# A change to a kernel

A Trainium2 kernel in raw Bass. Each change is traced through the code before it is run; then its result is given, and at the end why.

## The inputs

From the reference program:

~~~python
D_MODEL = 1024
BATCH = 1
SEQ = 256
DEPTH = 2
N_MIXERS = 2
HEAD_DIM = 64
N_HEADS = D_MODEL // HEAD_DIM
N_KV = 4
GQA = N_HEADS // N_KV
ROT_DIM = HEAD_DIM // 4
ROPE_THETA = 500000.0
NORM_EPS = 1e-6
Q_W = N_HEADS * HEAD_DIM
KV_W = N_KV * HEAD_DIM
CMP_LEN = 32
CMP_STRIDE = 16
CMP_HID = 4 * HEAD_DIM
SEL_BLOCK = 64
SEL_COUNT = 8
WINDOW = 256
NSA_Q_BLOCK = 32
NSA_IN = 2 * Q_W + 6 * KV_W + 3 * N_HEADS
MOBA_BLOCK = 256
MOBA_TOPK = 3
MOBA_Q_BLOCK = 8
MOBA_IN = 2 * Q_W + 2 * KV_W
N_A = (DEPTH + 1) // 2
N_B = DEPTH // 2
DEPTH_2 = 1
N_HEADS_A = 8
N_KV_A = 2
GROUP_A = N_HEADS_A // N_KV_A
N_HEADS_B = 8
WINDOW_2 = 128
WIN_BLOCK = 128
T5_BUCKETS = 32
T5_MAX_DIST = 128
GRID_W = 64
NA_ROWS = 8
NA_COLS = 16
PEER_HEADS = 8
PEER_KEYS = 128
N_EXPERTS = PEER_KEYS * PEER_KEYS
PEER_QDIM = 256
PEER_HALF = PEER_QDIM // 2
PEER_TOPK = 16
PEER_CHUNK = 128
EPS = 1e-6
NEG = -1e30
W_QA = N_HEADS_A * HEAD_DIM
W_KVA = N_KV_A * HEAD_DIM
W_B = N_HEADS_B * HEAD_DIM
def setup_inputs(seed=0):
    out = dict(first_inputs(seed))
    for name, value in second_inputs(seed + 1).items():
        if name != "x":
            out[name + "_2"] = value
    return out
def setup_inputs(seed=0):
    import zlib
    import numpy as np
    out = dict(_drawn_inputs(seed))
    spreads = {}
    factors = {'norm_g': 6.432,
     'ada_b': 2.982,
     'nsa_q_norm': 8.0,
     'nsa_k_norm': 8.0,
     'nsa_cmp_pe': 3.628,
     'nsa_cmp_b1': 8.0,
     'nsa_gate_b': 5.795,
     'moba_q_norm': 8.0,
     'moba_k_norm': 8.0,
     'norm1_g_2': 21.429,
     'sink_a_2': 8.0,
     'out_norm_a_2': 44.288,
     'out_norm_b_2': 36.448,
     'final_g_2': 8.618,
     'b_ada_2': 4.033,
     't5_table_2': 8.0,
     'rpb_b_2': 8.0,
     'norm2_g_2': 8.0,
     'w_query_2': 4.751,
     'sub_keys_2': 4.713,
     'u_experts_2': 5.243,
     'v_experts_2': 4.731}
    for name, (base, spread) in spreads.items():
        noise = np.random.default_rng([zlib.crc32(name.encode()), seed]).standard_normal(out[name].shape)
        drawn = base * np.exp(spread * noise) if base else spread * noise
        out[name] = __import__('jax').numpy.asarray(drawn.astype(out[name].dtype))
    for name, factor in factors.items():
        out[name] = (out[name] * factor).astype(out[name].dtype)
    return out
~~~

## The kernel

This version passes the check below. Parts that the changes do not touch are left out, as marked.

~~~python
from contextlib import ExitStack
import numpy as np
import concourse.bass as bass
from concourse import mybir
F32 = mybir.dt.float32
F32R = mybir.dt.float32r
I32 = mybir.dt.int32
U32 = mybir.dt.uint32
ALU = mybir.AluOpType
ACT = mybir.ActivationFunctionType
AX = mybir.AxisListType.X
P = 128
S = 256
NT = S // P
D = 1024
DC = D // P
HD = 64
NH = 16
NKV = 4
GQA = NH // NKV
ROT = HD // 4
HALF = ROT // 2
THETA = 500000.0
EPS = 1e-6
CMP_LEN, CMP_STRIDE = 32, 16
NCMP = (S - CMP_LEN) // CMP_STRIDE + 1
CPAD = 32
CMP_HID = 4 * HD
NPAIR = CMP_LEN * HD // P
NEG = -1e30
FLOOR = -1e29
# ... lines 32 to 42 stand in the diff
BLK = 4
COLS = [("c", 8), ("c_2", 8), ("norm_g", 16), ("ada_b", 48), ("b_ada_2", 48), ("norm1_g_2", 8), ("norm2_g_2", 8),
        ("out_norm_a_2", 4), ("out_norm_b_2", 4), ("nsa_cmp_b1", 4)]
ROWS = [("nsa_q_norm", HD), ("nsa_k_norm", 3 * HD), ("moba_q_norm", HD), ("moba_k_norm", HD), ("nsa_gate_b", 3 * NH),
        ("sink_a_2", HA)]
def offsets(table):
    at, out = 0, {}
    for name, n in table:
        out[name] = (at, at + n)
        at += n
    return out, at
COL_AT, NCOL = offsets(COLS)
# ... lines 55 to 83 left out
def build(nc, st, a, dbg):
    V, A, G, T, Y = (Line(nc, st, e, n) for e, n in (
        (nc.vector, "vec"), (nc.scalar, "act"), (nc.gpsimd, "pool"), (nc.tensor, "pe"), (nc.sync, "sp")))
    ve, ac, po, pe, sy = nc.vector, nc.scalar, nc.gpsimd, nc.tensor, nc.sync
    def sb(name, shape, dt=F32):
        return st.enter_context(nc.sbuf_tensor(name, shape, dt))
    arena = sb("arena", [P, ARENA])
    top = [0]
    def carve(shape, stack, dt=F32):
        n = int(np.prod(shape[1:]))
        at = top[0]
        top[0] = at + n
        assert top[0] <= ARENA, (top[0], ARENA)
        stack.callback(top.__setitem__, 0, at)
        view = arena[0:shape[0], at:at + n]
# ... lines 99 to 105 left out
    def load(dst, src, name, eng=None):
        return Load(nc, st, name).did((eng or sy).dma_start(dst, src))
# ... lines 108 to 111 left out
    banks = [Bank(st.enter_context(nc.psum_tensor(f"bank{i}", [P, 512], F32))) for i in range(8)]
    turn = {"proj": 0, "spare": 0}
    spare_pair = [2]
    def proj_bank():
        b = banks[turn["proj"] % 2]
        turn["proj"] += 1
        return b
    def spare_bank():
        b = banks[spare_pair[0] + turn["spare"] % 2]
        turn["spare"] += 1
# ... lines 122 to 132 left out
    causal = sb("causal", [P, S])
    cmp_mask = sb("cmp_mask", [P, NT, CPAD])
    iota_k = sb("iota_k", [P, P])
# ... lines 136 to 145 left out
    hkT = sb("hkT", [P, 3, S])
    layers = ExitStack()
    st.callback(layers.close)
    raw_all = sb("raw", [P, 4, D])
    ring = [raw_all[:].rearrange("p a n -> p (a n)")] + [carve([P, DC * WT], layers) for i in range(RING - 1)]
    hT = carve([P, DC, S], layers)
    def col(name, lo=0, hi=None):
        s, e = COL_AT[name]
        return cols[:, s + lo:(e if hi is None else s + hi)]
    def row(name, lo=0, hi=None):
        s, e = ROW_AT[name]
        return rows[:, s + lo:(e if hi is None else s + hi)]
# ... lines 158 to 160 left out
    m_rows = load(rows[:], a["rows"].broadcast_to([P, NROW]), "ld_rows", ac)
# ... lines 162 to 164 left out
    def stream(src, chunks, width):
# ... lines 166 to 169 left out
        return tile, slot_load[i].did(sy.dma_start(tile, src.rearrange("(c p) n -> p c n", p=P))), i
    m_z = G.did(po.memset(ident[:], 0.0))
    G.need(m_z)
    m_ident = G.did(po.affine_select(out=ident[:], in_=ident[:], compare_op=ALU.not_equal, fill=1.0, base=0,
                                     pattern=[[-1, P]], channel_multiplier=1))
    m_z = G.did(po.memset(causal[:], 0.0))
    m_p = G.did(po.memset(pow_half[:], -0.5))
    m_ones = G.did(po.memset(ones[:], 1.0))
    m_c0 = G.did(po.memset(cmp_mask[:], 0.0))
    G.need(m_z)
    m_causal = G.did(po.affine_select(out=causal[:, P:S], in_=causal[:, P:S], compare_op=ALU.is_ge, fill=NEG, base=0,
                                      pattern=[[-1, P]], channel_multiplier=1))
    G.need(m_c0)
    for t in range(NT):
        m = G.did(po.affine_select(out=cmp_mask[:, t, :], in_=cmp_mask[:, t, :], compare_op=ALU.is_ge, fill=NEG,
                                   base=t * P - (CMP_LEN - 1), pattern=[[-CMP_STRIDE, CPAD]], channel_multiplier=1))
    G.need(m)
    m_cmask = G.did(po.memset(cmp_mask[:, :, NCMP:CPAD], NEG))
    m_iota = G.did(po.iota(iota_k[:], [[1, P]], base=0, channel_multiplier=0, allow_small_or_imprecise_dtypes=True))
# ... lines 189 to 192 left out
    for j in range(HALF):
        m_f = G.did(po.memset(freq[:, j:j + 1], float(np.float32(THETA) ** np.float32(-2.0 * j / ROT))))
# ... lines 195 to 197 left out
    for t in range(NT + 1):
        m = V.did(ve.tensor_scalar(ang[:, 0, t, :], freq[:], posf[:, t:t + 1], None, ALU.mult))
# ... lines 200 to 209 left out
    m = V.did(ve.tensor_scalar(ang[:, 1], ang[:, 0], float(1.0 / two_pi), magic, ALU.mult, ALU.add))
    V.need(m)
    m = V.did(ve.tensor_scalar(ang[:, 1], ang[:, 1], -magic, None, ALU.add))
    for p in parts:
        V.need(m)
        m = V.did(ve.scalar_tensor_tensor(out=ang[:, 0], in0=ang[:, 1], scalar=-p, in1=ang[:, 0], op0=ALU.mult,
# ... lines 216 to 220 left out
    m = V.did(ve.scalar_tensor_tensor(out=ang[:, 2], in0=ang[:, 0], scalar=-1.0, in1=ang[:, 0], op0=ALU.mult,
# ... lines 222 to 230 left out
    m_rope = V.did(ve.tensor_scalar(sind[:, :, 0:HALF], sind[:, :, HALF:ROT], -1.0, None, ALU.mult))
# ... lines 232 to 246 left out
    def ask_chunks():
        while chunk_count["asked"] < min(len(chunk_order), chunk_count["used"] + CHUNKS):
            i, (l, j, c) = chunk_count["asked"] % CHUNKS, chunk_order[chunk_count["asked"]]
            src = a["ada_w"][l] if l < 2 else a["w_ada_2"]
            A.need(chunk_free[i])
            chunk_mark[i] = chunk_load[i].did(ac.dma_start(chunk_buf[i], src[c * P:(c + 1) * P, j * WT:(j + 1) * WT]))
            chunk_count["asked"] += 1
    def ada_steps(layer, j):
# ... lines 255 to 268 left out
        whole = (layer, j) in FIRST
        if whole:
            w, m_w, slot = stream(a["ada_w"][layer][:, j * WT:(j + 1) * WT], DC, WT)
        for c in range(DC):
            yield
            if whole:
                V.need(m_w)
                src = w[:, c, :]
            else:
# ... lines 278 to 280 left out
                src = chunk_buf[i]
            factor = silu_c[:, layer // 2, c:c + 1]
            if c == 0:
                V.need(m_silu, acc_read[k])
                m = V.did(ve.tensor_scalar(acc, src, factor, None, ALU.mult))
            else:
                V.need(m)
                m = V.did(ve.scalar_tensor_tensor(out=acc, in0=src, scalar=factor, in1=acc, op0=ALU.mult, op1=ALU.add))
            if whole:
                slot_free[slot] = m
# ... lines 291 to 295 left out
        def sum_partitions():
# ... lines 297 to 306 left out
            else:
# ... lines 308 to 312 left out
                b.free = A.did(ac.activation(gate_row[gate_of(layer, j)][:, half * 512:(half + 1) * 512], b.t[:], ACT.Copy))
# ... lines 314 to 325 left out
    current = []
# ... lines 327 to 341 left out
    def row_rstd(dst, src, width, marks, scratch):
        V.need(*marks)
        m = V.did(ve.tensor_tensor_reduce(out=scratch, in0=src, in1=src, scale=1.0, scalar=0.0, op0=ALU.mult,
                                          op1=ALU.add, accum_out=dst))
        V.need(m)
        m = V.did(ve.tensor_scalar(dst, dst, 1.0 / width, EPS, ALU.mult, ALU.add))
        G.need(m, m_pow)
        return G.did(po.tensor_tensor(dst, dst, pow_half[:, 0:1], ALU.pow))
    def to_columns(src, marks, put):
        out = []
        for half in range(2):
            b = spare_bank()
            T.need(b.free, m_ident, *marks)
            for i in range(4):
                c = 4 * half + i
                last = pe.transpose(b.t[:, i * P:(i + 1) * P], src[:, c * P:(c + 1) * P], ident[:])
# ... lines 358 to 360 left out
    def scaled_columns(t, factor, shift=None):
        def put(half, bank, m_t):
            e = A if half else V
            e.need(m_t)
            for i in range(4):
                c = 4 * half + i
                dst, src = hT[:, c, t * P:(t + 1) * P], bank[:, i * P:(i + 1) * P]
                add = None if shift is None else shift[:, c:c + 1]
                if half:
                    m = A.did(ac.activation(dst, src, ACT.Identity, scale=factor[:, c:c + 1],
                                            bias=0.0 if add is None else add))
                elif add is None:
                    m = V.did(ve.tensor_scalar(dst, src, factor[:, c:c + 1], None, ALU.mult))
                else:
                    m = V.did(ve.tensor_scalar(dst, src, factor[:, c:c + 1], add, ALU.mult, ALU.add))
# ... lines 376 to 379 left out
    def modulated(layer, norm, shift, scale):
        xn, m_xn = (probs_three[:, 0:D], scores_pair), [None] * NT
        def normalised(t):
            V.need(row_rstd(stat[:, t:t + 1], x[:, t, :], D, [x_mark[t]], xn[t]))
            m_xn[t] = V.did(ve.tensor_scalar(xn[t], x[:, t, :], stat[:, t:t + 1], None, ALU.mult))
        def turn_over(t):
            h_mark[t] = to_columns(xn[t], [m_xn[t]], scaled_columns(t, mod_a, ada[layer][:, shift:shift + DC]))
        def begin():
# ... lines 388 to 390 left out
            m_mod = V.did(ve.scalar_tensor_tensor(out=mod_a[:], in0=ada[layer][:, scale:scale + DC], scalar=1.0,
                                                  in1=norm, op0=ALU.add, op1=ALU.mult))
# ... lines 393 to 400 left out
    def project(src, width, use, tile=None):
        w, m_w, slot = tile or stream(src, DC, width)
        for t in range(NT):
# ... lines 404 to 408 left out
            slot_free[slot] = m = T.did(last)
# ... lines 410 to 412 left out
    def project_cols(src, width, use, tile=None):
        if h_mark[NT - 1] is None:
            run_later()
        w, m_w, slot = tile or stream(src, DC, width)
        for i in range(width // P):
            b = proj_bank()
            T.need(b.free, m_w, *[m for ms in h_mark for m in ms])
            for c in range(DC):
                last = pe.matmul(b.t[:, 0:S], w[:, c, i * P:(i + 1) * P], hT[:, c, :], start=c == 0, stop=c == DC - 1)
            slot_free[slot] = m = T.did(last)
            run_later()
            b.free = use(i, b.t[:, 0:S], m)
            trickle(3)
    hn = sb("head_ms", [P, NH])
    def head_norm(src, dst, n, g, tab, post, tmp, marks, g_heads=None):
        s3, d3, t3 = (v.rearrange("p (h d) -> p h d", d=HD) for v in (src, dst, tmp))
        np_ = src.shape[0]
        A.need(*marks)
        m = A.did(ac.activation(tmp, src, ACT.Square))
# ... lines 432 to 434 left out
        m = V.did(ve.tensor_scalar(hn[0:np_, 0:n], hn[0:np_, 0:n], 1.0 / HD, EPS, ALU.mult, ALU.add))
        G.need(m, m_pow)
        m = G.did(po.tensor_tensor(hn[0:np_, 0:n], hn[0:np_, 0:n], pow_half[0:np_, 0:n], ALU.pow))
        V.need(m)
        m_src = V.did(ve.tensor_tensor(d3, s3, hn[0:np_, 0:n].unsqueeze(2).broadcast_to([np_, n, HD]), ALU.mult))
        V.need(m_src, m_rows)
        m = V.did(ve.scalar_tensor_tensor(out=d3, in0=d3, scalar=post, in1=g[0:np_, :].unsqueeze(1).broadcast_to([np_, n, HD]),
                                          op0=ALU.mult, op1=ALU.mult))
        cc = cosd[0:np_, tab, :].unsqueeze(1).broadcast_to([np_, n, ROT])
        G.need(m, m_rope)
        s_lo = sind[0:np_, tab, 0:HALF].unsqueeze(1).broadcast_to([np_, n, HALF])
        s_hi = sind[0:np_, tab, HALF:ROT].unsqueeze(1).broadcast_to([np_, n, HALF])
        G.did(po.tensor_tensor(t3[:, :, ROT:ROT + HALF], d3[:, :, HALF:ROT], s_lo, ALU.mult))
        G.did(po.tensor_tensor(t3[:, :, ROT + HALF:2 * ROT], d3[:, :, 0:HALF], s_hi, ALU.mult))
        m = G.did(po.tensor_tensor(t3[:, :, 0:ROT], d3[:, :, 0:ROT], cc, ALU.mult))
        G.need(m)
        return m_src, G.did(po.tensor_tensor(d3[:, :, 0:ROT], t3[:, :, 0:ROT], t3[:, :, ROT:2 * ROT], ALU.add))
    def q_tile_use(qT, j, tab_g, bufs):
        def use(t, ps, m):
            qn, tmp = bufs[t]
            m_src, mq = head_norm(ps, qn[:], 8, tab_g, t, HD ** -0.5, tmp[:], [m])
            def turn_over():
# ... lines 457 to 461 left out
                b.free = A.did(ac.activation(qT[:, 4 * j:4 * j + 4, t * P:(t + 1) * P],
                                             b.t[:].rearrange("p (i n) -> p i n", i=4), ACT.Copy))
# ... lines 464 to 466 left out
    def kv_tile_use(kT, v_sb, g, bufs):
        def use(t, ps, m):
# ... lines 469 to 472 left out
            m_v = A.did(ac.activation(v_sb[:, t, :], ps[:, NKV * HD:2 * NKV * HD], ACT.Copy))
            G.need(mk)
            mk = G.did(po.tensor_copy(dup.rearrange("p (g u d) -> p g u d", g=NKV, u=2),
                                      kn[:, 0:NKV * HD].rearrange("p (g d) -> p g d", g=NKV).unsqueeze(2).broadcast_to(
                                          [P, NKV, 2, HD])))
            def turn_over():
# ... lines 479 to 483 left out
                b.free = A.did(ac.activation(kT[:, :, t * P:(t + 1) * P], b.t[:].rearrange("p (i n) -> p i n", i=NKV),
                                             ACT.Copy))
# ... lines 486 to 494 left out
    def add_outputs(head, n, v_dims, probs):
        c, half = head // 2, slice(HD * (head % 2), HD * (head % 2) + HD)
        key = (6 + c // 4, head % 2)
        out = banks[key[0]].t[half, (c % 4) * P:(c % 4 + n) * P].rearrange("p (h q) -> p h q", q=P)
        inst = pe.matmul(out, v_dims, probs, start=key not in opened, stop=True, skip_group_check=True)
        opened.add(key)
        return inst
    def attend(heads, branches, q_of, bias_of, first_of, causal_keys, marks, begin, done, sink=None):
# ... lines 503 to 518 left out
        def scores(u):
            t, w, hs, (k_of, _, _, _) = units[u]
            b = banks[2 + u % 2]
            T.need(b.free, *marks)
            for j, h in enumerate(hs):
# ... lines 524 to 526 left out
            for j, h in enumerate(hs):
# ... lines 528 to 538 left out
            for j, h in enumerate(hs):
# ... lines 540 to 546 left out
        def normalise(u):
# ... lines 548 to 555 left out
            else:
                V.need(V.did(ve.reciprocal(sc, rs)))
                V.need(V.did(ve.scalar_tensor_tensor(out=sc, in0=sc, scalar=1e30, in1=of_heads(gate[:, t, :], hs),
                                                     op0=ALU.min, op1=ALU.mult)))
            for j in range(len(hs)):
                part = soft["probs"][u % 3][:, j * w:(j + 1) * w]
                m_nm[u] = V.did(ve.tensor_scalar(part, part, sc[:, j:j + 1], None, ALU.mult))
        def turned(u):
            t, w, hs, _ = units[u]
            b = banks[4 + u % 2]
# ... lines 566 to 571 left out
            b.free = m_cp[u] = A.did(ac.activation(soft["probsT"][u % 2][:], b.t[:], ACT.Copy))
        def outputs(u):
            t, w, hs, (_, v_of, v_group, _) = units[u]
            if u == 0 or units[u - 1][0] != t:
                T.need(banks[6].free, banks[7].free)
# ... lines 577 to 588 left out
            if u + 1 == n or units[u + 1][0] != t:
                banks[6].free, banks[7].free = done(t, m)
# ... lines 591 to 604 left out
    def times_z(zT):
        def done(t, m):
            V.need(m)
            out = []
            for half in range(2):
                cs, ts = slice(4 * half, 4 * half + 4), slice(t * P, (t + 1) * P)
                out.append(V.did(ve.tensor_tensor(hT[:, cs, ts], banks[6 + half].t[:].rearrange("p (c q) -> p c q", c=4),
                                                  zT[:, cs, ts], ALU.mult)))
            oz_mark[t] = out
            return out
        return done
    def gated_out(w_src, layer, stack, begin_next, rstd=None):
# ... lines 617 to 620 left out
        for j in range(2):
            w, m_w, slot = stream(w_src[:, j * WT:(j + 1) * WT], DC, WT)
            for t in range(NT):
                row_of_gate, dst = gate_row[gate][:, j * 512:(j + 1) * 512], x[:, t, j * 512:(j + 1) * 512]
                for n, cs in enumerate(halves):
# ... lines 626 to 630 left out
                    slot_free[slot] = m = T.did(last)
                    V.need(m, *m_g, x_mark[t])
                    if rstd is None:
                        m = V.did(ve.tensor_tensor(tmp[t], b.t[:], row_of_gate, ALU.mult))
                    else:
                        m = V.did(ve.scalar_tensor_tensor(out=tmp[t], in0=b.t[:], scalar=rstd(t, n), in1=row_of_gate,
                                                          op0=ALU.mult, op1=ALU.mult))
                    b.free = gate_read[gate] = m
                    V.need(m)
                    x_mark[t] = V.did(ve.tensor_tensor(dst, dst, tmp[t], ALU.add))
                if j == 0:
                    trickle(4)
                elif t == 0:
# ... lines 644 to 651 left out
    def causal_bias(h, t, w):
        return causal[:, P:S] if w == P else causal[:]
    with ExitStack() as s0:
# ... lines 655 to 661 left out
        qT = carve([P, NH // 2, S], s0)
        kTs = [carve([P, NKV, S], s0) for i in range(2)]
# ... lines 664 to 666 left out
        zT = carve([P, DC, S], s0)
# ... lines 668 to 680 left out
        mz1 = G.did(po.memset(hid[:], 0.0))
        mz2 = G.did(po.memset(vbd[:], 0.0))
        def x2_use(i2):
            def use(blk, ps, m):
                V.need(m)
                for g2 in range(2):
                    src = ps[g2 * HD:(g2 + 1) * HD, :].rearrange("p (m u) -> p u m", u=2)
                    for par in range(2):
                        mm = V.did(ve.tensor_copy(x2[par * HD:(par + 1) * HD, 2 * blk + g2, :], src[:, par, :]))
# ... lines 690 to 692 left out
        def cmp_inputs(i):
            lo = NH * HD + i * NKV * HD
            project_cols(w_in[:, lo:lo + NKV * HD], NKV * HD, x2_use(i))
            V.need(V.last(), m_pe, xpe_read[0])
            for g in range(NKV):
                flat = x2[:, g, :]
                for c0 in (0, 8):
                    src = x2[:, g, c0:c0 + 8 * NCMP].rearrange("p (n c) -> p c n", c=8)
                    m = V.did(ve.tensor_tensor(xpe[:, c0:c0 + 8, g, :], src,
                                               pe_sb[:, i, c0:c0 + 8].unsqueeze(2).broadcast_to([P, 8, NCMP]), ALU.add))
            xpe_mark[0] = m
        def cmp_hidden(i):
            w1, m_w, slot = stream(a["nsa_cmp_w1"][i], NPAIR, CMP_HID)
# ... lines 706 to 711 left out
            slot_free[slot] = xpe_read[0] = m = T.did(last)
            A.need(m, mz1, m_cols)
            for hb in range(2):
                m = A.did(ac.activation(hid[:, hb, :, 0:NCMP],
                                        b.t[:, hb * 64:hb * 64 + NKV * NCMP].rearrange("p (g n) -> p g n", g=NKV),
                                        ACT.Gelu_apprx_tanh, bias=col("nsa_cmp_b1", 2 * i + hb, 2 * i + hb + 1)))
            b.free = hid_mark[0] = m
        cmp_mark = {}
        def cmp_outputs(i):
# ... lines 721 to 726 left out
            if i == 0:
# ... lines 728 to 730 left out
                mk = G.did(po.tensor_copy(kc_n[:, HD:2 * HD], kc_n[:, 0:HD]))
# ... lines 732 to 742 left out
        def keys_values(i):
            lo = NH * HD + (2 + 2 * i) * NKV * HD
            project(w_in[:, lo:lo + WT], WT,
# ... lines 746 to 748 left out
        lo = NH * HD + 6 * NKV * HD
# ... lines 750 to 764 left out
        project(w_in[:, lo:lo + 3 * NH], 3 * NH, gate_use)
# ... lines 766 to 773 left out
        def cmp_scores(t):
            T.need(banks[2].free, banks[3].free, cmp_mark["k"], *m_ready)
            for par in range(2):
                for g in range(NKV):
                    for r2 in range(2):
                        h = GQA * g + 2 * r2 + par
                        half = slice(HD * par, HD * par + HD)
                        last = pe.matmul(banks[2 + par].t[:, (NKV * r2 + g) * CPAD:(NKV * r2 + g + 1) * CPAD],
# ... lines 782 to 785 left out
            for par in range(2):
                m = V.did(ve.tensor_tensor(smc[:, par], banks[2 + par].t[:, 0:2 * NKV * CPAD].rearrange("p (h n) -> p h n", n=CPAD),
                                           cmp_mask[:, t, :].unsqueeze(1).broadcast_to([P, 2 * NKV, CPAD]), ALU.add))
                banks[2 + par].free = m
# ... lines 790 to 795 left out
            m = V.did(ve.tensor_tensor(sm3, sm3, red[:, 0, :].unsqueeze(2).broadcast_to([P, NH, CPAD]), ALU.subtract))
# ... lines 797 to 803 left out
            for par in range(2):
                r4 = red[:, 2, :].rearrange("p (a r g) -> p a r g", a=2, r=2)[:, par]
                g4 = gates[:, 0, t, :].rearrange("p (g r a) -> p a r g", a=2, r=2)[:, par]
                m = V.did(ve.tensor_tensor(r4, r4, g4, ALU.mult))
            V.need(m)
            cmp_probs[0] = V.did(ve.tensor_tensor(sm3, sm3, red[:, 2, :].unsqueeze(2).broadcast_to([P, NH, CPAD]), ALU.mult))
        def cmp_turned(t):
            T.need(cmp_probs[0], banks[4].free)
            for r in range(GQA):
                last = pe.transpose(banks[4].t[:, r * P:(r + 1) * P],
                                    smc[:, r % 2, NKV * (r // 2):NKV * (r // 2 + 1)].rearrange("p g n -> p (g n)"), ident[:])
            V.need(T.did(last))
            banks[4].free = cmp_copied[t] = V.did(ve.tensor_copy(cmp_pT[:, t], banks[4].t[:].rearrange("p (r q) -> p r q", r=GQA)))
# ... lines 817 to 828 left out
        for j in range(2):
            at = lo + 3 * NH + j * WT
            project_cols(w_in[:, at:at + WT], WT, z_cols(zT, j))
        run_later()
        half_of = lambda h: slice(HD * (h % 2), HD * (h % 2) + HD)
# ... lines 834 to 845 left out
    with ExitStack() as s1:
        w_in = a["moba_w_in"]
        qT = carve([P, NH // 2, S], s1)
        kT = carve([P, NKV, S], s1)
# ... lines 850 to 852 left out
        zT = carve([P, DC, S], s1)
# ... lines 854 to 872 left out
    with ExitStack() as s2:
        w_in = a["w_in_2"]
        bias_a = carve([P, HA, 3 * P], s2)
        bias_b = carve([P, NT, HB, S], s2)
        qT = carve([P, NH // 2, S], s2)
        kaT = carve([P, KVA, S], s2)
        kbT = carve([P, HB // 2, S], s2)
# ... lines 880 to 884 left out
        def q_use(first):
            def use(i, ps, m):
                A.need(m)
                return A.did(ac.activation(qT[:, first + i, :], ps, ACT.Copy, scale=HD ** -0.5))
# ... lines 889 to 899 left out
        def v_use(dst):
            def use(t, ps, m):
                V.need(m)
                return V.did(ve.tensor_copy(dst[:, t, :], ps))
            return use
        project(None, wk, v_use(va), (kv_w[:, :, wk:2 * wk], *kv_rest))
        at = wa + 2 * wk
        project_cols(w_in[:, at:at + WT], WT, q_use(HA // 2))
# ... lines 908 to 911 left out
        project_cols(w_in[:, at + WT:at + 2 * WT], WT, kb_use)
        project(w_in[:, at + 2 * WT:at + 3 * WT], WT, v_use(vb))
        V.need(m_rows)
        m_ns = V.did(ve.tensor_scalar(nsink[:], row("sink_a_2"), -1.0, None, ALU.mult))
# ... lines 916 to 922 left out
        def normed(t, m):
            A.need(m, squares_read[0])
            V.need(m)
            for half in range(2):
                bank, cs = banks[6 + half].t[:].rearrange("p (c q) -> p c q", c=4), slice(4 * half, 4 * half + 4)
                m_s = A.did(ac.activation(squares[:, cs, :], bank, ACT.Square))
                V.need(m_s)
                for c in range(4):
                    mv = V.did(ve.tensor_scalar(hT[:, 4 * half + c, t * P:(t + 1) * P], bank[:, c, :],
                                                norm_cols[:, 4 * half + c:4 * half + c + 1], None, ALU.mult))
                banks[6 + half].free = mv
            oz_mark[t] = [banks[6].free, banks[7].free]
            def sum_squares():
# ... lines 936 to 943 left out
                b.free = V.did(ve.tensor_scalar(rstds[:, t, :], b.t[:, 0:2], 1.0 / (HA * HD), EPS, ALU.mult, ALU.add))
                G.need(b.free, m_pow)
                V.need(G.did(po.tensor_tensor(rstds[:, t, :], rstds[:, t, :], pow_half[:, 0:2], ALU.pow)))
# ... lines 947 to 953 left out
               bias_of, lambda h: nsink[:, h:h + 1] if h < HA else 3e38, False, [*m_ready, m_ba, m_bb], lambda t: None,
               normed, sink=row("sink_a_2"))
        run_later()
        begin, finish = modulated(2, col("norm2_g_2"), 24, 32)
        gated_out(a["w_out_2"], 2, s2, begin, lambda t, half: rstds[:, t, half:half + 1])
        assert not fillers
        if "x3" in dbg:
            Y.need(*x_mark)
            stores.append(load(dbg["x3"].rearrange("(t p) d -> p t d", p=P), x[:], "st_x3"))
        finish()
        run_later()
        meet()
# ... lines 966 to 978 stand in the diff
        e.sem_inc(s, 2)
    mat = arena[:, 0:PK * S].rearrange("p (e t) -> p e t", e=PK)
# ... lines 981 to 994 stand in the diff
            for u, h in ((u_hi, h_hi), (u_hi, h_lo), (u_lo, h_hi)):
# ... lines 996 to 1010 stand in the diff
        ve.tensor_copy(a_hi[k][:], src).then_inc(s_link, 1)
        ve.wait_ge(s_link, b + 3)
        ve.tensor_tensor(a_lo[k][:], src, a_hi[k][:].bitcast(F32), ALU.subtract).then_inc(s_a, 1)
    def quad_load(b, slot):
        if not isinstance(b, int):
            sy.wait_ge(s_ulo, b - 1)
        sy.dma_start(raw_all[:, slot, :], a["u"][bass.ds(b, 1)].rearrange("o p n -> (o p) n")).then_inc(s_quad[slot], 16)
    def quad_split(b, turn, slot):
        ac.wait_ge(s_quad[slot], turn * 16 + 16)
        if not isinstance(b, int):
            ac.wait_ge(s_z, b - 1)
# ... lines 1022 to 1046 stand in the diff
        V.need(m_hh)
        m_hl = V.did(ve.tensor_tensor(h_lo[:], hT[:], h_hi[:].bitcast(F32), ALU.subtract))
        top[0] = max(top[0], FIRST_Z * S)
        qsT = carve([P, 2 * PH, S], s3)
        keysT = carve([P, 2 * PH, PK], s3)
        sc = carve([P, NT, 2 * PH, PK], s3)
        sc2 = carve([P, 2, PK], s3)
        top_v, top_f = (carve([P, NT, PH, 2, PTOP], s3) for _ in range(2))
        top_i = carve([P, NT, PH, 2, PTOP], s3, U32)
        cand, eq = (qsT[:, 8 * x:8 * x + 8, :].rearrange("p (h) (i j) -> p h i j", j=PTOP) for x in range(2))
        cand2 = carve([P, 2, PTOP * PTOP], s3)
        best = carve([P, PH, PTOP], s3)
# ... lines 1059 to 1065 left out
        def top16(src, work, vals, idx, marks):
            V.need(V.last(), *marks)
            m = V.did(ve.max(vals[:, 0:8], src))
            V.need(m)
            V.did(ve.max_index(idx[:, 0:8], vals[:, 0:8], src))
            m = V.did(ve.match_replace(work, vals[:, 0:8], src, -3.4e38))
# ... lines 1072 to 1076 left out
        def scores(j, m_q):
            for t in range(NT):
                b = banks[2 + t]
                T.need(b.free, m_q, m_keys)
                for i in range(4):
                    hh = 4 * j + i
                    last = pe.matmul(b.t[:, i * PK:(i + 1) * PK], qsT[:, hh, t * P:(t + 1) * P], keysT[:, hh, :],
# ... lines 1084 to 1087 left out
                b.free = m_sc = A.did(ac.activation(sc[:, t, 4 * j:4 * j + 4, :], b.t[:].rearrange("p (i n) -> p i n", i=4),
                                                    ACT.Copy))
# ... lines 1090 to 1092 left out
        for j in range(4):
            def use(i, ps, m, j=j):
                A.need(m)
                return A.did(ac.activation(qsT[:, 4 * j + i, :], ps, ACT.Copy))
            project_cols(a["w_query_2"][:, j * WT:(j + 1) * WT], WT, use)
            later.append(lambda j=j, m_q=A.last(): scores(j, m_q))
        Y.need(slot_free[0])
        for k in range(4):
            quad_load(k, k)
        run_later()
        for k in range(4):
            quad_split(k, 0, k)
        for e in (T, Y, A, G):
# ... lines 1106 to 1112 stand in the diff
            if ahead:
                if isinstance(b, int):
                    sy.wait_ge(s_ulo, b + 3)
                    ac.wait_ge(s_z, b + 3)
                quad_load(b + 4, k)
                quad_split(b + 4, i + 1, k)
        with nc.Fori(0, FIRST_Z // 4 - 1, engines=(mybir.EngineType.SP, mybir.EngineType.Activation, mybir.EngineType.Pool,
                                                   mybir.EngineType.PE)) as i:
# ... lines 1121 to 1127 stand in the diff
            V.need(m, *m_scored)
            m = V.did(ve.tensor_tensor(cand, top_v[:, t, :, 0, :].unsqueeze(3).broadcast_to([P, PH, PTOP, PTOP]),
                                       top_v[:, t, :, 1, :].unsqueeze(2).broadcast_to([P, PH, PTOP, PTOP]), ALU.add))
            for h in range(PH):
                m = top16(cand[:, h].rearrange("p i j -> p (i j)"), cand2[:, h % 2, :], best[:, h, :], best_i[:, h, :], [m])
            V.need(m)
            V.did(ve.tensor_scalar(rank_u[:, 0], best_i, 4, None, ALU.logical_shift_right))
            m = V.did(ve.tensor_scalar(rank_u[:, 1], best_i, 15, None, ALU.bitwise_and))
            V.need(m)
            m = V.did(ve.tensor_copy(rank, rank_u))
            for side in range(2):
                V.need(m, m_iota)
                m = V.did(ve.tensor_tensor(eq, rank[:, side].unsqueeze(3).broadcast_to([P, PH, PTOP, PTOP]),
                                           iota_k[:, 0:PTOP].unsqueeze(1).unsqueeze(1).broadcast_to([P, PH, PTOP, PTOP]),
                                           ALU.is_equal))
                V.need(m)
                m = V.did(ve.tensor_tensor(eq, eq, top_f[:, t, :, side, :].unsqueeze(2).broadcast_to([P, PH, PTOP, PTOP]),
                                           ALU.mult))
# ... lines 1146 to 1148 left out
            m = V.did(ve.tensor_tensor(weight[:, t], best, best[:, :, 0:1].broadcast_to([P, PH, PTOP]), ALU.subtract))
        A.need(m)
        m = A.did(ac.activation(weight, weight, ACT.Exp))
        for t in range(NT):
# ... lines 1153 to 1156 left out
            V.need(mm)
            mm = V.did(ve.tensor_tensor(hk[:, t, 2], weight[:, t], gsum.unsqueeze(2).broadcast_to([P, PH, PTOP]), ALU.mult))
            b = banks[2 + t]
            T.need(mm, b.free)
            for i in range(3):
                last = pe.transpose(b.t[:, i * P:(i + 1) * P], hk[:, t, i].rearrange("p h k -> p (h k)"), ident[:])
            mm = T.did(last)
            V.need(mm)
            b.free = V.did(ve.tensor_copy(hkT[:, :, t * P:(t + 1) * P], b.t[:, 0:3 * P].rearrange("p (i n) -> p i n", i=3)))
        if "hk" in dbg:
            Y.need(V.last())
            stores.append(load(dbg["hk"], hkT[:], "st_hk"))
# ... lines 1169 to 1224 stand in the diff
        if done:
            ac.wait_ge(s_past, zpast_used[k])
            last = ac.activation(zpast[k][:, 0:done], zbank[k].t[:, 0:done], ACT.Gelu_apprx_tanh)
        if done < S:
            last = ac.activation(mat[:, b, done:S], zbank[k].t[:, done:S], ACT.Gelu_apprx_tanh)
# ... lines 1230 to 1356 stand in the diff
        V.need(V.last())
        for h in range(2):
            m = V.did(ve.tensor_tensor(tmp[:, h * 512:(h + 1) * 512], outb[2 * t + h].t[:],
                                       gate_row[1][:, h * 512:(h + 1) * 512], ALU.mult))
        V.need(m)
        m = V.did(ve.tensor_tensor(x[:, t, :], x[:, t, :], tmp, ALU.add))
        m = row_rstd(stat[:, t:t + 1], x[:, t, :], D, [m], tmp)
        V.need(m, m_fg)
        m = V.did(ve.scalar_tensor_tensor(out=x[:, t, :], in0=x[:, t, :], scalar=stat[:, t:t + 1],
                                          in1=final_g, op0=ALU.mult, op1=ALU.mult))
        Y.need(m)
        stores.append(load(a["out"].rearrange("(t p) d -> t p d", p=P)[t], x[:, t, :], f"st_out{t}"))
    for m in stores:
        sy.wait_ge(*m)
# ... lines 1371 to 1377 left out
def kernel(**inputs):
# ... lines 1379 to 1387 left out
    cpos = pos[_np.minimum(_np.arange(CPAD) * CMP_STRIDE + CMP_LEN - 1, S - 1)]
# ... lines 1389 to 1399 left out
    tok = _np.arange(S)
# ... lines 1401 to 1407 left out
    arrays["bias_b"] = bb.reshape(HB, NT, P, S).transpose(2, 1, 0, 3)
    arrays["keysT"] = f["sub_keys_2"][0].reshape(2 * PH, PK, P).transpose(2, 0, 1)
    arrays["u"] = f["u_experts_2"][0].reshape(PK, PK, DC, P).transpose(1, 3, 2, 0).reshape(PK, P, D)
    arrays["v"] = f["v_experts_2"][0].reshape(PK, PK, D).transpose(1, 0, 2)
    arrays["final_g"] = f["final_g_2"][None, :]
# ... lines 1413 to 1418 left out
    aps["out"] = nc.dram_tensor("out", (S, D), F32, kind="ExternalOutput").ap()
# ... lines 1420 to 1423 left out
~~~

## The check

Each version is built for the chip and then run in the instruction-level simulator with its race detector on. The run must end, and the outputs must be finite and agree with the reference within bounds. A version can fail by a data race, a semaphore race, a deadlock, NaN or inf, wrong values, a read of memory that it has not written, or a refusal by the build. The simulator fills memory that was never written with NaN and refuses most reads of bytes that still belong to an earlier tile. The race detector takes semaphore waits and drains, with what follows from them, as order. Queue order serves between TensorE's matmuls and transposes, except in the row-tile case below; on another engine it does not order a compute instruction's write after an earlier compute instruction's read, whatever the distance. It also counts as data races, when nothing orders them, two engines on one PSUM bank and 32-partition quadrant, reads included; two matmuls from different row tiles of one tiling mode into one bank and quadrant; and two Pool instructions in which different Q7 cores both read or both write the same 16 partitions, the cores being counted from each operand's start partition. A wait on an engine's compute instruction covers its earlier compute instructions. Most reads of SBUF or PSUM bytes last written under another tensor's name are refused, padding included.

## Change 1, to the kernel above

~~~diff
--- before.py
+++ after.py
@@ -32,11 +32,10 @@
 WT = 512
 RING = 3
 ARENA = 32768
-TOK = 8
+TOK = 4
 FIRST_Z = 48
 LEAD = 2
 TAIL_Z = 4
-KEEP = FIRST_Z + LEAD + S // TOK + TAIL_Z
 HA, HB = 8, 8
 KVA = 2
 PH, PK, PTOP = 8, 128, 16
@@ -966,13 +965,11 @@
     split = {}
     for name in ("u", "v"):
         split[name] = [[sb(f"{name}_{part}{k}", [P, D], F32R) for k in range(2)] for part in ("hi", "lo")]
-    raw = {name: [raw_all[:, 2 * n + k, :] for k in range(2)] for n, name in enumerate(("u", "v"))}
     h_hi, h_lo = sb("h_hi", [P, DC, S], F32R), sb("h_lo", [P, DC, S], F32R)
     a_hi, a_lo = ([sb(f"a_{part}{k}", [P, S], F32R) for k in range(2)] for part in ("hi", "lo"))
     zpast = [gate_row[0][:, k * S:(k + 1) * S] for k in range(2)]
     def new_sem(name):
         return st.enter_context(nc.semaphore(name))
-    s_load = {(n, k): new_sem(f"s_load_{n}{k}") for n in ("u", "v") for k in range(2)}
     s_uhi, s_ulo, s_vhi, s_vlo, s_z, s_gelu, s_a, s_out, s_link = (
         new_sem(n) for n in ("s_uhi", "s_ulo", "s_vhi", "s_vlo", "s_z", "s_gelu", "s_a", "s_out", "s_link"))
     for e, s in ((ac, s_uhi), (po, s_ulo), (ac, s_vhi), (ve, s_vlo), (pe, s_z), (ac, s_gelu), (ve, s_a), (pe, s_out), (ve, s_link)):
@@ -981,14 +978,9 @@
     zbank, outb = banks[0:2], banks[4:8]
     quad = [(split[n][0][k][:], split[n][1][k][:]) for n in ("u", "v") for k in range(2)]
     s_quad = [new_sem(f"s_load_quad{k}") for k in range(4)]
-    def at(i, k):
-        return i * 2 + k
-    def block_of(i, k):
-        return mat[:, bass.ds(at(i, k), 1), :].rearrange("p o t -> p (o t)")
-    def z_product(b, slot):
+    def z_product(b, slot, k):
         pe.wait_ge(s_ulo, b + 3)
         pe.wait_ge(s_gelu, b + 1)
-        k = slot % 2
         u_hi, u_lo = (quad[slot][x].rearrange("p (c e) -> p c e", c=DC) for x in range(2))
         n = 0
         for c in range(DC):
@@ -996,15 +988,15 @@
                 last = pe.matmul(zbank[k].t[:, 0:S], u[:, c, :], h[:, c, :], start=n == 0, stop=n == 3 * DC - 1)
                 n += 1
         last.then_inc(s_z, 1)
-    def out_matmuls(b, k, slot, start=False, stop=False):
+    def out_matmuls(b, k, slot):
         pe.wait_ge(s_vlo, b + 3)
         pe.wait_ge(s_a, b + 3)
         for t in range(NT):
             for n, (x, y) in enumerate(((a_hi, 0), (a_hi, 1), (a_lo, 0))):
                 for h in range(2):
                     last = pe.matmul(outb[2 * t + h].t[:], x[k][:, t * P:(t + 1) * P],
-                                     quad[slot][y][:, h * 512:(h + 1) * 512], start=start and n == 0,
-                                     stop=stop and n == 2, skip_group_check=True)
+                                     quad[slot][y][:, h * 512:(h + 1) * 512], start=b == 0 and n == 0,
+                                     stop=b == PK - 1 and n == 2, skip_group_check=True)
         last.then_inc(s_out, 1)
     def split_a(b, k, src):
         ve.wait_ge(s_out, b + 1)
@@ -1022,25 +1014,6 @@
         ac.activation(quad[slot][0], raw_all[:, slot, :], ACT.Copy).then_inc(s_uhi, 1)
         po.wait_ge(s_uhi, b + 3)
         po.tensor_tensor(quad[slot][1], raw_all[:, slot, :], quad[slot][0].bitcast(F32), ALU.subtract).then_inc(s_ulo, 1)
-    def u_load(i, k):
-        sy.wait_ge(s_ulo, at(i, k) + 1)
-        sy.dma_start(raw["u"][k], a["u"][bass.ds(at(i, k), 1)].rearrange("o p n -> (o p) n")).then_inc(s_load["u", k], 16)
-    def u_split(i, k):
-        ac.wait_ge(s_load["u", k], (i - FIRST_Z // 2 - 1) * 16 + 16)
-        ac.wait_ge(s_z, at(i, k) + 1)
-        ac.activation(split["u"][0][k][:], raw["u"][k], ACT.Copy).then_inc(s_uhi, 1)
-        po.wait_ge(s_uhi, at(i, k) + 3)
-        po.tensor_tensor(split["u"][1][k][:], raw["u"][k], split["u"][0][k][:].bitcast(F32), ALU.subtract).then_inc(s_ulo, 1)
-    def v_split(i, k):
-        sy.wait_ge(s_vlo, at(i, k) + 1)
-        sy.dma_start(raw["v"][k], a["v"][bass.ds(at(i, k), 1)].rearrange("o p n -> (o p) n")).then_inc(s_load["v", k], 16)
-        ac.wait_ge(s_load["v", k], (i - KEEP // 2) * 16 + 16)
-        ac.wait_ge(s_out, at(i, k) + 1)
-        ac.activation(split["v"][0][k][:], raw["v"][k], ACT.Copy).then_inc(s_vhi, 1)
-        ve.wait_ge(s_vhi, at(i, k) + 3)
-        ve.tensor_tensor(split["v"][1][k][:], raw["v"][k], split["v"][0][k][:].bitcast(F32), ALU.subtract).then_inc(s_vlo, 1)
-    def after(i, k):
-        return (i, 1) if k == 0 else (i + 1, 0)
     with ExitStack() as s3:
         V.need(*[m for ms in h_mark for m in ms])
         m_hh = V.did(ve.tensor_copy(h_hi[:], hT[:]))
@@ -1106,7 +1079,7 @@
             e.need(m_hl, T.last(), A.last())
         def kept_block(i, k, ahead):
             b = i * 4 + k
-            z_product(b, k)
+            z_product(b, k, k % 2)
             ac.wait_ge(s_z, b + 3)
             ac.activation(mat[:, bass.ds(b, 1), :].rearrange("p o t -> p (o t)"), zbank[k % 2].t[:, 0:S],
                           ACT.Gelu_apprx_tanh).then_inc(s_gelu, 1)
@@ -1121,7 +1094,7 @@
             for k in range(4):
                 kept_block(i, k, True)
         for k in range(4):
-            kept_block(FIRST_Z // 4 - 1, k, k < 2)
+            kept_block(FIRST_Z // 4 - 1, k, k < 3)
         for t in range(NT):
             V.need(V.last())
             m = V.did(ve.tensor_copy(top_f[:, t], top_i[:, t]))
@@ -1169,56 +1142,62 @@
             V.need(stores[-1])
         m_hkT = V.last()
     layers.close()
-    n_group, nq = S // TOK, TOK // 4
+    n_group = S // TOK
     s_one, s_weighted, s_gm, s_gc, s_gx, s_past = (
         new_sem(n) for n in ("s_one", "s_weighted", "s_gate_mm", "s_gate_copy", "s_gate_mul", "s_past"))
-    one_hot = [split["v"][0][k][:].rearrange("p (j n) -> p j n", j=TOK) for k in range(2)]
-    weighted = [raw_all[:, 2 + k, :].rearrange("p (j n) -> p j n", j=TOK) for k in range(2)]
+    one_hot = split["v"][0][1][:].rearrange("p (k j n) -> p k j n", k=2, j=TOK)
+    weighted = raw_all[:, 3, :].rearrange("p (k j n) -> p k j n", k=2, j=TOK)
     iota_w = iota_k[:].unsqueeze(1).broadcast_to([P, TOK, P])
-    zpast_used = [0, 0]
-    def gate_banks(g):
-        return [banks[2 + (nq * g + q) % 6] for q in range(nq)]
+    z_before = [FIRST_Z + LEAD + (g + 1) * (PK - FIRST_Z - LEAD - TAIL_Z) // n_group for g in range(n_group)]
+    def u_slot(b):
+        return (b - FIRST_Z) % 3
+    def u_next(b):
+        if b >= PK:
+            return
+        slot = u_slot(b)
+        sy.wait_ge(s_ulo, b)
+        quad_load(b, slot)
+        turn = FIRST_Z // 4 + (b - FIRST_Z) // 3
+        ac.wait_ge(s_z, b)
+        quad_split(b, turn, slot)
+    def gate_bank(g):
+        return banks[2 + g % 6]
     def one_hots(g):
         k = g % 2
         if g == 0:
             ve.wait_ge(s_ulo, FIRST_Z + 2)
             ve.wait_ge(s_z, FIRST_Z + 2)
         if g >= 2:
-            ve.wait_ge(s_gm, nq * (g - 1))
-        ve.tensor_tensor(one_hot[k], iota_w, hkT[:, 0, g * TOK:(g + 1) * TOK].unsqueeze(2).broadcast_to([P, TOK, P]),
+            ve.wait_ge(s_gm, g - 1)
+        ve.tensor_tensor(one_hot[:, k], iota_w, hkT[:, 0, g * TOK:(g + 1) * TOK].unsqueeze(2).broadcast_to([P, TOK, P]),
                          ALU.is_equal).then_inc(s_one, 1)
         for j in range(TOK):
             t = g * TOK + j
-            last = ve.tensor_scalar(weighted[k][:, j, :], iota_k[:], hkT[:, 1, t:t + 1], hkT[:, 2, t:t + 1], ALU.is_equal,
+            last = ve.tensor_scalar(weighted[:, k, j, :], iota_k[:], hkT[:, 1, t:t + 1], hkT[:, 2, t:t + 1], ALU.is_equal,
                                     ALU.mult)
         last.then_inc(s_weighted, 1)
     def gate_matmuls(g):
         pe.wait_ge(s_one, g + 1)
         pe.wait_ge(s_weighted, g + 1)
-        if g >= 3:
-            pe.wait_ge(s_gc, nq * (g - 2))
-            pe.wait_ge(s_gx, nq * (g - 2))
-        for q, b in enumerate(gate_banks(g)):
-            for j in range(4):
-                last = pe.matmul(b.t[:, j * P:(j + 1) * P], one_hot[g % 2][:, 4 * q + j, :].bitcast(F32),
-                                 weighted[g % 2][:, 4 * q + j, :], start=True, stop=True)
-            last.then_inc(s_gm, 1)
-    def known(g):
-        return FIRST_Z + LEAD + g + 1
-    def gate_tokens(g, q):
-        return slice(g * TOK + 4 * q, g * TOK + 4 * q + 4)
-    def gate_copies(g):
-        for q, b in enumerate(gate_banks(g)):
-            ac.wait_ge(s_gm, nq * g + q + 1)
-            ac.activation(mat[:, known(g):PK, gate_tokens(g, q)],
-                          b.t[:].rearrange("p (k e) -> p e k", k=4)[:, known(g):PK, :], ACT.Copy).then_inc(s_gc, 1)
-    def gate_multiplies(g):
-        ve.wait_ge(s_gelu, known(g) + 2)
-        for q, b in enumerate(gate_banks(g)):
-            ve.wait_ge(s_gc, nq * g + q + 1)
-            dst = mat[:, 0:known(g), gate_tokens(g, q)]
-            ve.tensor_tensor(dst, b.t[:].rearrange("p (k e) -> p e k", k=4)[:, 0:known(g), :], dst,
-                             ALU.mult).then_inc(s_gx, 1)
+        if g >= 6:
+            pe.wait_ge(s_gc, g - 5)
+            pe.wait_ge(s_gx, g - 5)
+        for j in range(TOK):
+            last = pe.matmul(gate_bank(g).t[:, j * P:(j + 1) * P], one_hot[:, g % 2, j, :].bitcast(F32),
+                             weighted[:, g % 2, j, :], start=True, stop=True)
+        last.then_inc(s_gm, 1)
+    def gates_of(g, lo, hi):
+        return gate_bank(g).t[:].rearrange("p (k e) -> p e k", k=TOK)[:, lo:hi, :], mat[:, lo:hi, g * TOK:(g + 1) * TOK]
+    def gate_copy(g):
+        src, dst = gates_of(g, z_before[g], PK)
+        ac.wait_ge(s_gm, g + 1)
+        ac.activation(dst, src, ACT.Copy).then_inc(s_gc, 1)
+    def gate_multiply(g):
+        src, dst = gates_of(g, 0, z_before[g])
+        ve.wait_ge(s_gelu, z_before[g] + 2)
+        ve.wait_ge(s_gc, g + 1)
+        ve.tensor_tensor(dst, src, dst, ALU.mult).then_inc(s_gx, 1)
+    past_count, zpast_used = [0], [0, 0]
     def gelus(b, done):
         k = b % 2
         ac.wait_ge(s_z, b + 3)
@@ -1230,127 +1209,88 @@
         last.then_inc(s_gelu, 1)
     def past_multiply(b, done):
         k = b % 2
-        ve.wait_ge(s_gelu, b + 3)
         if done:
+            ve.wait_ge(s_gelu, b + 3)
             ve.tensor_tensor(mat[:, b, 0:done], mat[:, b, 0:done], zpast[k][:, 0:done], ALU.mult).then_inc(s_past, 1)
             past_count[0] += 1
             zpast_used[k] = past_count[0]
-    past_count = [0]
-    def u_next(b):
-        if b < KEEP:
-            u_load(b // 2, b % 2)
-            u_split(b // 2, b % 2)
     ac.wait_ge(*m_hkT)
     po.wait_ge(*m_hkT)
     for b in range(FIRST_Z, FIRST_Z + LEAD):
-        z_product(b, b % 2)
+        z_product(b, u_slot(b), b % 2)
         gelus(b, 0)
-        u_next(b + 2)
+        u_next(b + 3)
     one_hots(0)
     one_hots(1)
     for g in range(n_group):
-        b = FIRST_Z + LEAD + g
-        z_product(b, b % 2)
+        done = g * TOK
+        for b in range(z_before[g - 1] if g else FIRST_Z + LEAD, z_before[g]):
+            z_product(b, u_slot(b), b % 2)
+            gelus(b, done)
+            u_next(b + 3)
+            past_multiply(b, done)
         gate_matmuls(g)
-        gelus(b, g * TOK)
-        u_next(b + 2)
-        gate_copies(g)
-        past_multiply(b, g * TOK)
-        gate_multiplies(g)
+        gate_copy(g)
+        gate_multiply(g)
         if g + 2 < n_group:
             one_hots(g + 2)
     s_vquad = [new_sem(f"s_load_vquad{k}") for k in range(4)]
-    def v_slot(b):
-        return (b + 2) % 4
-    def v_quad_load(b):
-        slot = v_slot(b)
+    V_ORDER = (3, 1, 2, 0)
+    def last_u(slot):
+        return max(b for b in range(FIRST_Z, PK) if u_slot(b) == slot)
+    def v_load(b):
+        slot = V_ORDER[b % 4]
         if b >= 4:
             sy.wait_ge(s_vlo, b - 1)
-        elif slot >= 2:
-            sy.wait_ge(s_gm, nq * n_group)
+        elif slot == 3:
+            sy.wait_ge(s_gm, n_group)
         else:
-            sy.wait_ge(s_ulo, KEEP - 2 + slot + 3)
+            sy.wait_ge(s_ulo, last_u(slot) + 3)
         sy.dma_start(raw_all[:, slot, :], a["v"][b]).then_inc(s_vquad[slot], 16)
-    def v_quad_hi(b):
-        slot = v_slot(b)
+    def v_hi(b):
+        slot = V_ORDER[b % 4]
         ac.wait_ge(s_vquad[slot], 16 * (b // 4) + 16)
         if b >= 4:
             ac.wait_ge(s_out, b - 1)
-        elif slot >= 2:
-            ac.wait_ge(s_gm, nq * n_group)
+        elif slot == 3:
+            ac.wait_ge(s_gm, n_group)
         else:
-            ac.wait_ge(s_z, KEEP - 2 + slot + 3)
+            ac.wait_ge(s_z, last_u(slot) + 3)
         ac.activation(quad[slot][0], raw_all[:, slot, :], ACT.Copy).then_inc(s_vhi, 1)
-    def v_quad_lo(b):
-        slot = v_slot(b)
+    def v_lo(b):
+        slot = V_ORDER[b % 4]
         ve.wait_ge(s_vhi, b + 3)
         ve.tensor_tensor(quad[slot][1], raw_all[:, slot, :], quad[slot][0].bitcast(F32), ALU.subtract).then_inc(s_vlo, 1)
-    for b in range(2):
-        v_quad_load(b)
-    for b in range(FIRST_Z + LEAD + n_group, KEEP):
-        z_product(b, b % 2)
+    v_load(0)
+    for b in range(PK - TAIL_Z, PK):
+        z_product(b, u_slot(b), b % 2)
         gelus(b, S)
+        u_next(b + 3)
         past_multiply(b, S)
-        u_next(b + 2)
-        if b == KEEP - TAIL_Z:
-            v_quad_hi(0)
-            v_quad_lo(0)
-        if b == KEEP - TAIL_Z + 1:
-            v_quad_hi(1)
-            v_quad_lo(1)
+    for b in range(1, 3):
+        v_load(b)
+    for b in range(3):
+        v_hi(b)
+        v_lo(b)
     for e in (ve, pe):
-        e.wait_ge(s_gx, nq * n_group)
-        e.wait_ge(s_gc, nq * n_group)
+        e.wait_ge(s_gx, n_group)
+        e.wait_ge(s_gc, n_group)
     ve.wait_ge(s_past, past_count[0])
-    def kept_a(b):
-        split_a(b, b % 2, mat[:, b, :])
-    kept_a(0)
-    for b in range(KEEP):
-        if b + 2 < KEEP:
-            v_quad_load(b + 2)
-            v_quad_hi(b + 2)
-            v_quad_lo(b + 2)
-        if b + 1 < KEEP:
-            kept_a(b + 1)
-        if b < KEEP - 1:
-            out_matmuls(b, b % 2, v_slot(b), start=b == 0)
-    first = KEEP // 2
-    for k in range(2):
-        sy.wait_ge(s_vlo, KEEP - 4 + k + 3)
-        u_load(first, k)
-        ac.wait_ge(s_out, KEEP - 4 + k + 3)
-        u_split(first, k)
-    v_split(first, 0)
-    z_product(KEEP, 0)
-    out_matmuls(KEEP - 1, 1, v_slot(KEEP - 1))
-    zg = [hkT[:, k, :] for k in range(2)]
-    s_mul = new_sem("s_mul")
-    ve.sem_inc(s_mul, 2)
-    def rest_block(i, k, ahead=2, stop=False):
-        ac.wait_ge(s_z, at(i, k) + 3)
-        ac.wait_ge(s_a, at(i, k) + 1)
-        ac.activation(zg[k], zbank[k].t[:, 0:S], ACT.Gelu_apprx_tanh).then_inc(s_gelu, 1)
-        ve.wait_ge(s_gelu, at(i, k) + 3)
-        ve.tensor_tensor(zg[k], zg[k], block_of(i, k), ALU.mult).then_inc(s_mul, 1)
-        if ahead >= 2:
-            u_load(i + 1, k)
-            u_split(i + 1, k)
-        ve.wait_ge(s_mul, at(i, k) - KEEP + 3)
-        split_a(at(i, k), k, zg[k])
-        if ahead >= 1:
-            v_split(*after(i, k))
-            z_product(at(i, k) + 1, 1 - k)
-        out_matmuls(at(i, k), k, 2 + k, stop=stop)
-    with nc.Fori(KEEP // 2, PK // 2 - 1) as i:
-        rest_block(i, 0)
-        rest_block(i, 1)
-    rest_block(PK // 2 - 1, 0, ahead=1)
-    rest_block(PK // 2 - 1, 1, ahead=0, stop=True)
+    split_a(0, 0, mat[:, 0, :])
+    for b in range(PK):
+        if b + 3 < PK:
+            v_load(b + 3)
+            v_hi(b + 3)
+            v_lo(b + 3)
+        if b + 1 < PK:
+            split_a(b + 1, (b + 1) % 2, mat[:, b + 1, :])
+        out_matmuls(b, b % 2, V_ORDER[b % 4])
     for e in (ve, ac, pe):
         e.wait_ge(s_out, PK + 2)
     tmp = arena[:, 0:D]
-    sy.wait_ge(s_ulo, PK + 2)
-    final_g = raw_all[:, 0, :]
+    final_slot = V_ORDER[(PK - 4) % 4]
+    sy.wait_ge(s_vlo, PK - 4 + 3)
+    final_g = raw_all[:, final_slot, :]
     m_fg = load(final_g, a["final_g"].broadcast_to([P, D]), "ld_final_g")
     V.need(*[m for m in (A.last(),) if m])
     for t in range(NT):
~~~

### Trace

1. Hunks in order.
 - Constants: `TOK` 8→4, `KEEP` gone.
 - `raw`, `s_load`, `at`, `block_of`, `u_load`, `u_split`, `v_split`, `after` gone. `z_product` takes a zbank index. `out_matmuls` derives start/stop from `b`.
 - `kept_block`: the last trip looks ahead for `k < 3`.
 - Gate phase: `one_hot` in `split["v"][0][1]`, `weighted` in raw slot 3, one bank of 2..7 per group, `z_before`, u blocks on a ring of three slots.
 - `past_multiply`: its wait moves under `if done`.
 - V phase: `V_ORDER`, `last_u`, `v_load/v_hi/v_lo`, all 128 blocks unrolled, the rest loop gone.
 - Tail: `final_g` goes to slot 3.

2. Schedule numbers. `n_group` = 64, and `z_before[g]` = 50 + (g+1)*74//64: 51 for g=0, 87 for g=31, 124 for g=63. The tail covers 124..127. Blocks 48 and 49 are the lead, 50..123 lie in groups, and every block 0..127 gets one z product.

3. Do the u slots match the lookahead? `kept_block(11, k, k < 3)` has b = 44, 45, 46 and loads 48, 49, 50 into slots 0, 1, 2. `u_slot` gives 0, 1, 2. The split's turn is 12, so it waits for 208 on `s_quad`. `u_next(51)` has slot 0 and turn 12 + 1 = 13, wait 224. For 127 the slot is 79%3 = 1 and the turn 38; slot 1 had 12 kept loads, then 49, 52, ..., 127, the last being index 38. The counts agree.

4. Is raw or split overwritten early on that ring? `sy.wait_ge(s_ulo, b)` with b=51 means block 48's lo (its value is b+3 = 51) is done, and that lo followed the hi, so both raw readers are past. `ac.wait_ge(s_z, b)` at 51 is block 48's z product, the reader of `quad[0]`. Pool's lo write waits `s_uhi` 54, which follows that ACT wait. In the lead, `u_next(51)` comes after z(48) was issued, so there is no cycle. For 127: `s_ulo` ≥ 127 is block 124, whose slot is 76%3 = 1, the same slot. Ordered.

5. Is slot 3 free for the gate operands? Block 47 used it last. `one_hots(0)` waits `s_ulo` 50 and `s_z` 50, both block 47. It writes `one_hot[:, k]`, 512 floats, with 2*4*128 = 1024 filling the tile, and four `weighted` rows of 128 on VectorE. Reuse at g≥2 waits `s_gm` g-1, which is group g-2's matmuls. Nothing reads an unwritten half: group g's half is written before `s_one` and `s_weighted` reach g+1.

6. Gate banks. g=0..5 use banks 2..7, and g=6 returns to bank 2 and waits `s_gc`, `s_gx` ≥ 1, both from group 0. g=63 waits 58, group 57, the same bank (63-57 = 6). First uses: the last VectorE copies from banks 2 and 3 precede `one_hots(0)` on VectorE and PE waits `s_one`; banks 4..7 were last used before the earlier `meet()`, and its implementation is left out. ACT reads first, and VectorE waits `s_gc` g+1, so the two readers never share the bank together. Four starts in one bank clear bits, as the Trainium skill's PSUM page says, but each column slice has a single matmul with nothing to accumulate.

7. Do copies and multiplies cover each (block, token) once? Group g copies blocks `z_before[g]`..127 and multiplies 0..`z_before[g]`-1. Block 50 (g=0, done 0): gelu over all tokens, and every group's multiply includes it. Block b of group g: tokens under 4g hold gate copies from g' < g, as b ≥ `z_before[g-1]`; `past_multiply` scales those by `zpast`, and the later tokens take gelu and then multiplies g..63. Block 124: all 256 tokens are copies, done = S. Complete, no double product.

8. Does the moved wait open a race? At done=0 `past_multiply` touches nothing, and `gate_multiply(0)` waits `s_gelu` 53, block 50's gelu. For done>0 the wait b+3 covers this `zpast` write and the earlier ACT gate copies. `gelus` waits `s_past` at the count left by b-2, the same `zpast` half. VectorE's multiplies of groups before g touch blocks below `z_before[g-1]` while ACT in group g writes blocks from there up. Disjoint.

9. Arena life. The `mat` blocks that lie over s3 tiles are all from 48 up; `ac.wait_ge(*m_hkT)` precedes the first such ACT write and the VectorE writes follow its own chain. The removed code used `hkT` as scratch; no such write remains.

10. V slots: `last_u` is 126 for slot 0, 127 for slot 1, 125 for slot 2. `v_load(0)` to slot 3 waits `s_gm` 64, past every `weighted` read. `v_load(1)` waits `s_ulo` 130, `v_load(2)` 128, `v_load(3)` 129. `v_hi(0)` waits `s_gm` 64, the last `one_hot` reads; `v_hi(1)` waits `s_z` 130, `v_hi(2)` 128, `v_hi(3)` 129. For b=4: `s_vlo` ≥ 3 is lo(0) and `s_out` ≥ 3 is out(0), both slot 3. The `v_lo` writes follow through `s_vhi`. For b=127: slot 0, `s_vquad` 16*31+16 = 512, `s_out` ≥ 126 is out(123), the same slot.

11. Queue cycles? On SP, `v_load(0)` stands ahead of the load of 127, but `s_gm` 64 needs only z up to 123 and `one_hots(63)`. `v_load(1)` waits for block 127's lo, whose load precedes it. In the output loop at b=1, `v_hi(4)` waits out(0), already issued; out(0) needs `s_a` 3 and `s_vlo` 3, both earlier on VectorE. At b=124, `v_load(127)` waits `s_vlo` 126, lo(123), long issued. No cycle.

12. Outputs. `split_a` reads `mat` after VectorE waited `s_gx` 64, `s_gc` 64 and all of `s_past`, so same-engine writes are also covered by a semaphore, which the Trainium skill's VectorE page gives as one cure for a same-engine read-after-write. `outb` reuses gate banks 4..7 after PE's waits on the same two. Start is at b=0, n=0, one group per bank; stop at b=127, n=2. `a_hi[k]` reuse waits `s_out` b+1, which is out(b-2).

13. Tail. `final_slot` = `V_ORDER[0]` = 3; `s_vlo` ≥ 127 is lo(124), the last slot 3 user. `tmp` over `mat` 0..3 is written after `s_out` 130, which follows all `split_a` reads through `s_a`.

14. Leftover names: no printed line uses `KEEP`, `raw`, `at(`, `block_of` or `s_load`. Only buffers and semaphores shrink, and operand dtypes stay as they were.

15. Weighing: slots, counts and banks closed everywhere. The riskiest new access is the V load into slot 1, whose last u block is 127; `sy.wait_ge(s_ulo, last_u(slot) + 3)` = 130 closes it, with `s_z` 130 for the split. The forecast is a pass.

Verdict before the run: it passes the check (chance of passing: 90 in 100).

### Result

The version passed the check. It also gave the right result on a Trainium2 chip.

## Why change 1 passed

A near version failed with a data race:

~~~text
RaceCondition: Single-core race (core 0)
WRITE(raw) without proper synchronization with prior op WRITE(raw) that updates s_load_vquad0 to 512, but this WRITE only waited on s_load_vquad0 >= 496. Both are SDMA packets (numbered per (queue, engine) ring, over the whole run, in the order their producers registered them): prior is packets on HWDGE queue of SP (qSPDynamicHW) engines 0,1,2,3,4,5,6,7,8,9,10,11,12,13,14,15 (#291 on engine 0); current is packets on HWDGE queue of SP (qSPDynamicHW) engines 0,1,2,3,4,5,6,7,8,9,10,11,12,13,14,15 (#292 on engine 0): same ring (engine 0), but no packet from #291 up to (not including) #292 carries  [cut]
[cut]
~~~

From that version to this one:

~~~diff
--- before.py
+++ after.py
@@ -1289,6 +1289,7 @@
         e.wait_ge(s_out, PK + 2)
     tmp = arena[:, 0:D]
-    sy.wait_ge(s_ulo, PK + 2)
-    final_g = raw_all[:, 0, :]
+    final_slot = V_ORDER[(PK - 4) % 4]
+    sy.wait_ge(s_vlo, PK - 4 + 3)
+    final_g = raw_all[:, final_slot, :]
     m_fg = load(final_g, a["final_g"].broadcast_to([P, D]), "ld_final_g")
     V.need(*[m for m in (A.last(),) if m])
~~~

The place most easily broken is the reuse of a raw slot for `final_g`. The unrolled V phase now occupies all four slots to the end: with `V_ORDER = (3, 1, 2, 0)`, block 124 is the last in slot 3 and block 127 the last in slot 0.

This version loads `final_g` into slot 3 after `sy.wait_ge(s_vlo, PK - 4 + 3)`, that is 127. VectorE's lo(124) raises that count; it follows ACT's hi(124), which waited for `s_vquad[3]` at 512. So load and both reads of block 124 are over.

The near version kept slot 0 and `sy.wait_ge(s_ulo, PK + 2)`. That count, 130, tells only of the last U split. In the kernel before the change slot 0 also held V blocks for a while, but its last loads were U blocks, so the same wait protected it.

With V block 127 in slot 0, its load raises `s_load_vquad0` to 16·31 + 16 = 512. SP's strongest knowledge is `s_vlo` 126, so lo(123), so 496. Those are the message's two numbers.

The deciding rule is on the Trainium skill's DMA page: a shared ring does not order two DMAs that write the same bytes; the first's completion semaphore, carried to the second, does. The message applies it.

The trace in hindsight. The forecast was right. Step 13 decided it: "`s_vlo` ≥ 127 is lo(124), the last slot 3 user", which recounts correctly, though it leaves unsaid that lo(124) follows hi(124) through `s_vhi`. Step 15 put the riskiest access at V's load into slot 1; the near run broke at the `final_g` load instead, though the slot 1 wait, 130, is sound. Step 6 rested on the left-out body of `meet()` for banks 4..7 and said so. The pass settles that doubt for the checker, and the chip gave the right result.

To carry over. When a change moves a new stream into a buffer slot, recheck any later DMA that reuses the slot: its wait must cover the slot's new last user, since an old semaphore can be fully met while that user's load is still in flight.
